# A change to a kernel

A Trainium2 kernel in raw Bass. Each change is traced through the code before it is run; then its result is given, and at the end why.

## The inputs

From the reference program:

~~~python
D_MODEL = 1024
BATCH = 1
SEQ = 256
DEPTH = 2
HEAD_DIM = 64
MOBA_HEADS = 4
MOBA_BLOCK = 256
MOBA_TOPK = 3
SWA_Q_HEADS = 4
SWA_KV_HEADS = 2
SWA_WINDOW = 128
DIFF_HEADS = 4
DIFF_V_DIM = 2 * HEAD_DIM
A_Q = MOBA_HEADS * HEAD_DIM
B_Q = SWA_Q_HEADS * HEAD_DIM
B_KV = SWA_KV_HEADS * HEAD_DIM
C_QK = DIFF_HEADS * 2 * HEAD_DIM
C_V = DIFF_HEADS * DIFF_V_DIM
N_BRANCH = 3
SPLIT_SIZES = (A_Q, A_Q, A_Q, B_Q, B_KV, B_KV, C_QK, C_QK, C_V, N_BRANCH * D_MODEL)
IN_COLS = A_Q * 3 + B_Q + 2 * B_KV + 2 * C_QK + C_V + N_BRANCH * D_MODEL
D_FF = 2816
FFN_HALF = 0.5
ROPE_THETA = 10000.0
Q_BLOCK = 128
EPS = 1e-6
NEG = -1e30
kernel_name = "hybrid_moba_swa_diff_macaron"
_drawn_inputs = setup_inputs
def setup_inputs(seed: int = 0) -> dict:
    key = jax.random.key(seed)
    ks = jax.random.split(key, 32)
    L, D, F, dh = DEPTH, D_MODEL, D_FF, HEAD_DIM
    def w(k, shape, fan_in):
        return jax.random.normal(k, shape, jnp.float32) * fan_in ** -0.5
    def gain(k, shape):
        return 1.0 + 0.02 * jax.random.normal(k, shape, jnp.float32)
    def small(k, shape, sc):
        return sc * jax.random.normal(k, shape, jnp.float32)
    return {
        "x": jax.random.normal(ks[0], (BATCH, SEQ, D), jnp.float32),
        "ffn1_norm": gain(ks[1], (L, D)),
        "ffn1_w_gate": w(ks[2], (L, D, F), D),
        "ffn1_w_up": w(ks[3], (L, D, F), D),
        "ffn1_w_down": w(ks[4], (L, F, D), F),
        "mix_norm": gain(ks[5], (L, D)),
        "w_in": w(ks[6], (L, D, IN_COLS), D),
        "moba_q_norm": gain(ks[7], (L, dh)),
        "moba_k_norm": gain(ks[8], (L, dh)),
        "swa_q_norm": gain(ks[9], (L, dh)),
        "swa_k_norm": gain(ks[10], (L, dh)),
        "swa_sinks": small(ks[11], (L, SWA_Q_HEADS), 0.5),
        "diff_q_norm": gain(ks[12], (L, dh)),
        "diff_k_norm": gain(ks[13], (L, dh)),
        "diff_lambda_q1": small(ks[14], (L, dh), 0.1),
        "diff_lambda_k1": small(ks[15], (L, dh), 0.1),
        "diff_lambda_q2": small(ks[16], (L, dh), 0.1),
        "diff_lambda_k2": small(ks[17], (L, dh), 0.1),
        "diff_subln": gain(ks[18], (L, DIFF_V_DIM)),
        "w_branch_a": w(ks[19], (L, A_Q, D), A_Q),
        "w_branch_b": w(ks[20], (L, B_Q, D), B_Q),
        "w_branch_c": w(ks[21], (L, C_V, D), C_V),
        "w_out": w(ks[22], (L, D, D), D),
        "ffn2_norm": gain(ks[23], (L, D)),
        "ffn2_w_gate": w(ks[24], (L, D, F), D),
        "ffn2_w_up": w(ks[25], (L, D, F), D),
        "ffn2_w_down": w(ks[26], (L, F, D), F),
    }
def setup_inputs(seed=0):
    import zlib
    import numpy as np
    out = dict(_drawn_inputs(seed))
    spreads = {}
    factors = {'ffn1_norm': 3.959,
     'moba_q_norm': 8.0,
     'moba_k_norm': 8.0,
     'swa_q_norm': 8.0,
     'swa_k_norm': 8.0,
     'swa_sinks': 200.0,
     'diff_q_norm': 5.961,
     'diff_k_norm': 5.378,
     'diff_subln': 14.348,
     'ffn2_norm': 5.393}
    for name, (base, spread) in spreads.items():
        noise = np.random.default_rng([zlib.crc32(name.encode()), seed]).standard_normal(out[name].shape)
        drawn = base * np.exp(spread * noise) if base else spread * noise
        out[name] = __import__('jax').numpy.asarray(drawn.astype(out[name].dtype))
    for name, factor in factors.items():
        out[name] = (out[name] * factor).astype(out[name].dtype)
    return out
~~~

## The kernel

This version passes the check below. Parts that the changes do not touch are left out, as marked.

~~~python
from contextlib import ExitStack
import numpy as np
import concourse.bass as bass
from concourse import mybir
F32 = mybir.dt.float32
F32R = mybir.dt.float32r
I32 = mybir.dt.int32
ALU = mybir.AluOpType
ACT = mybir.ActivationFunctionType
AXIS_X = mybir.AxisListType.X
P = 128
S = 256
HALVES = S // P
D = 1024
KB = D // P
F = 2816
FC = 256
CHUNKS = F // FC
DH = 64
DEPTH = 2
EPS = 1e-6
NEG = -1e30
SCALE = DH ** -0.5
LAM_INIT = [0.8 - 0.6 * float(np.exp(-0.3 * layer)) for layer in range(DEPTH)]
QA, KA, VA, QB, KBC, VB, QC, KC, VC, GATES = 0, 256, 512, 768, 1024, 1152, 1280, 1792, 2304, 2816
PROJ = [(QC, 512), (KC, 512), (VC, 512), (QA, 512), (VA, 512), (KBC, 256)] + [(GATES + 512 * g, 512) for g in range(6)]
RING = 6
FFN_PAIRS = CHUNKS * 6
PROJ_PAIRS = sum(width // 128 for _, width in PROJ)
BRANCH_PAIRS = KB
# ... lines 31 to 40 left out
ROPE_GAIN, LAM_VEC, SINK = 0, 6 * DH, 10 * DH
# ... lines 42 to 54 stand in the diff
    "gate_done": 2 * CHUNKS, "gate_up_done": 2 * CHUNKS, "gate_summed": 2 * CHUNKS, "gate_scaled": 2 * CHUNKS, "silu_ready": 2 * CHUNKS, "hidden_ready": 2 * CHUNKS,
# ... lines 56 to 62 stand in the diff
    "lambda_sums": 1, "lambda_exps": 1,
}
CREDIT = {"pair_used": RING, "low_ready": 2 * RING}
def ring_slots(items, mix_first, mix_items):
# ... lines 67 to 70 left out
    first = mix_first % RING
# ... lines 72 to 81 left out
def build(nc, a):
    ctx = ExitStack()
    with ctx:
        def sb(name, shape, dt=F32):
            return ctx.enter_context(nc.sbuf_tensor(name, shape, dt))
# ... lines 87 to 92 left out
        oT_high = sb("oT_high", [P, KB, S], F32R)
        oT_low = sb("oT_low", [P, KB, S], F32R)
        gates = sb("gates", [P, HALVES, 3 * D])
        values = sb("values", [P, HALVES, 896])
        o_nat = sb("o_nat", [P, HALVES, D])
# ... lines 98 to 100 left out
        qk_raw = [work[:, 1024 * b:1024 * b + 1024].rearrange("p (t c) -> p t c", t=HALVES) for b in range(2)]
        merged = work[:, :].rearrange("p (t c) -> p t c", t=HALVES)
        roped = o_nat[:, :, 0:512]
        scratch = sb("scratch", [P, HALVES, 512])
        probs_of = [sb(f"probs{n}", [P, 2, 384]) for n in range(2)]
        probsT = sb("probsT", [P, 2, 384])
        ident = sb("ident", [P, P])
# ... lines 108 to 116 left out
        norm_sq, norm_scale, neg_lam = (small[:, 1, n:n + 2] for n in (4, 6, 8))
        neg_half = small[:, 3, :]
        stats = sb("stats", [P, 6, 2, 4])
        row_max_of, neg_max_of, row_sum_of, inv_sum_of, sink_diff_of, sink_exp_of = (
            [stats[:, i, n] for n in range(2)] for i in range(6))
        banks = ctx.enter_context(nc.psum_tensor("bank", [P, 8, 512], F32))
        bank = [banks[:, b] for b in range(8)]
        sem = {name: ctx.enter_context(nc.semaphore(name)) for name in PER_LAYER}
# ... lines 125 to 138 left out
        block = ctx.enter_context(nc.Block())
        def qk_blocks(first, count):
            base, per_half, c0 = (0, 4, 0) if first < 8 else (8, 2, 1024) if first < 12 else (12, 2, 1536)
# ... lines 142 to 148 stand in the diff
        def quarter(half, cols):
            return bank[4 + half + 2 * cols]
        def gate(branch, n):
            half, cols = QUARTERS[n]
            c0 = branch * D + 512 * cols
            return gates[:, half, c0:c0 + 512]
# ... lines 155 to 161 stand in the diff
            return range(first, first + 4)
        def stage_tiles(stage):
            return (oT_high, oT_low) if stage == ST_O else (xT_high, xT_low)
        def banks_split(stage, group, n):
            return BANKS_BEFORE[stage] + 2 * group + n + 1
        def value(name, layer, k):
            return layer * PER_LAYER[name] + (k + CREDIT.get(name, 0))
# ... lines 169 to 171 left out
        def _(sp):
            def fill(layer, n, sources, n_reg=None):
                slot = FILL_SLOT[n]
                sp.wait_ge(sem["low_ready"], value("low_ready", layer, (0 if n_reg is None else n_reg) + 2 * FILL_BEFORE[n] + 2))
                sp.sem_inc(sp_waited, 1)
                for dst, src in sources(raw[:, slot]):
                    sp.dma_start(dst, src).then_inc(fill_landed[slot], 16)
# ... lines 179 to 193 left out
            def wide(w, layer, k0):
                def sources(slot):
                    v = slot.rearrange("p (k c) -> p k c", k=2)
                    for k in range(2):
                        yield v[:, k], w[bass.ds(layer, 1), (k0 + k) * P:(k0 + k + 1) * P, :].rearrange("o p c -> p (o c)")
                return sources
            def local_heads(w, layer):
                def sources(slot):
                    v = slot.rearrange("p (k c) -> p k c", k=2)
                    for t in range(2):
                        yield v[t * DH:t * DH + DH], w[bass.ds(layer, 1), 2 * t * DH:2 * t * DH + 2 * DH, :].rearrange(
                            "o (k d) c -> d (o k) c", d=DH)
                return sources
# ... lines 207 to 229 left out
            def first_rows(k0, landed):
                v = raw[:, FILL_SLOT[0]].rearrange("p (k g c) -> p k g c", k=4, g=2)
                for g, w in enumerate((a["ffn1_w_gate"], a["ffn1_w_up"])):
                    sp.dma_start(v[:, k0:k0 + 2, g], rows(w, 0, k0, 2, 0, FC)).then_inc(landed, 16)
# ... lines 234 to 237 left out
            for layer in range(DEPTH):
                ffn(layer, 0, a["ffn1_w_gate"], a["ffn1_w_up"], a["ffn1_w_down"])
                n = MIX0 // 2
                for c0, width in PROJ:
                    if width == 512:
                        fill(layer, n, proj(layer, c0, width, 0, 4))
                        fill(layer, n + 1, proj(layer, c0, width, 4, 4))
                        n += 2
# ... lines 246 to 254 stand in the diff
                ffn(layer, FFN2_0, a["ffn2_w_gate"], a["ffn2_w_up"], a["ffn2_w_down"])
            for n, (half, cols) in enumerate(QUARTERS):
                columns = slice(512 * cols, 512 * cols + 512)
                sp.wait_ge(sem["residual_done"], value("residual_done", DEPTH, n - 3))
# ... lines 259 to 273 stand in the diff
        def context_column(u):
            return 512 + P * u
        def context_block(u):
            return u - 4
        @block.gpsimd
        def _(pool):
# ... lines 280 to 283 left out
            pool.drain()
# ... lines 285 to 304 left out
            def scale_heads(layer, chunk):
                _, heads, scale0, parts = ROPE_HEADS[chunk]
                total, v = (small[:, k, 0:HALVES * heads].rearrange("p (t h) -> p t h", t=HALVES) for k in (4 + ROPE_CHUNKS[chunk] % 2, 2))
                pool.wait_ge(sem["head_totals"], value("head_totals", layer, ROPE_CHUNKS[chunk]))
                pool.sem_inc(pool_waited, 1)
                pool.drain()
                c0 = 0
                for _, count, is_q in parts:
                    scale, eps = (1.0, EPS * DH) if is_q else (1.0 / DH, EPS)
                    pool.tensor_scalar(v[:, :, c0:c0 + count], total[:, :, c0:c0 + count], scale, eps, ALU.mult, ALU.add)
                    c0 += count
                pool.drain()
                pool.tensor_tensor(head_scale[:, :, scale0:scale0 + heads], v,
                                   neg_half[:, 0:HALVES * heads].rearrange("p (t h) -> p t h", t=HALVES), ALU.pow
# ... lines 319 to 325 stand in the diff
                pool.drain()
                pool.tensor_tensor(r, v, neg_half[:, 0:HALVES * 4], ALU.pow).then_inc(sem["heads_scaled"], 1)
# ... lines 328 to 344 left out
                pool.drain().then_inc(sem["tables_ready"], 1)
# ... lines 346 to 351 left out
        def _(pe):
            def three_passes(out, left_high, left_low, slot, cols, start, stop, release=0):
                first = nc.tensor.matmul(out, left_high, w_high[:, slot, cols], start=start, stop=False)
# ... lines 355 to 419 left out
            def last_pairs(layer, p, high, low, kb, start, before_last=None, before=None, release=0, banks=quarter, count=2):
                pe.wait_ge(sem["low_ready"], value("low_ready", layer, p + count))
                for n, (half, cols) in enumerate(QUARTERS):
                    if before:
                        before(n)
                    if n == 3 and before_last:
                        before_last()
                    for k in range(count):
                        last = three_passes(banks(half, cols)[:, :], token(high, kb + k, half), token(low, kb + k, half),
                                            PAIR_SLOT[p + k], slice(cols * 512, cols * 512 + 512), start and k == 0, k == count - 1,
                                            release)
                        release = 0
                    last.then_inc(sem["product_done"], 1)
# ... lines 433 to 442 left out
            def ffn(layer, first, stage, turned, chunks_before, after):
# ... lines 444 to 449 left out
                    pe.wait_ge(sem["blocks_low"], value("blocks_low", layer, banks_split(stage, 0, 0)))
# ... lines 451 to 455 left out
                pe.wait_ge(sem["blocks_low"], value("blocks_low", layer, banks_split(stage, 0, 1)))
                turn_group(layer, stage, 1, x)
                gate_up_pair(layer, first + 1, 1)
                pe.wait_ge(sem["blocks_low"], value("blocks_low", layer, banks_split(stage, 1, 0)))
                gate_up_pair(layer, first + 2, 2)
                turn_row(layer, 3 if chunks_before else 1)
                pe.wait_ge(sem["blocks_low"], value("blocks_low", layer, banks_split(stage, 1, 1)))
                gate_up_pair(layer, first + 3, 3, early_gate=True)
                def chunk(i, j, opens):
                    p = first + 4 + 6 * j
                    done = i * 2 + (chunks_before + 1 + j)
# ... lines 467 to 476 left out
                done = chunks_before + CHUNKS
                pe.wait_ge(sem["hidden_low"], value("hidden_low", layer, done))
                last_pairs(layer, first + FFN_PAIRS - 2, oT_high, oT_low, 0, False, after)
            def proj_pair(layer, chunk, j, release):
                p = MIX0 + sum(width // 128 for _, width in PROJ[:chunk]) + j
                width = PROJ[chunk][1]
                per_pair = 1024 // width
                pe.wait_ge(sem["low_ready"], value("low_ready", layer, p + 1))
                for n in range(per_pair):
                    k = j * per_pair + n
                    for half in range(HALVES):
                        last = three_passes(bank[2 * (chunk % 2) + half][:, 0:width], token(xT_high, k, half),
                                            token(xT_low, k, half), PAIR_SLOT[p], slice(n * width, (n + 1) * width),
                                            k == 0, k == KB - 1, release)
                        release = 0
# ... lines 492 to 509 stand in the diff
                else:
                    pe.wait_ge(sem["residual_done"], value("residual_done", layer, 4))
                q32, k32 = qk_blocks(qb, 1), qk_blocks(kb, 1)
                for t in range(2):
                    rows = slice(DH * t, DH * t + DH)
                    nc.tensor.matmul(bank[4 + t][:, 0:P], q32[rows, 0:P], k32[rows, 0:P], start=True, stop=True)
                    last = nc.tensor.matmul(bank[4 + t][:, P:3 * P], q32[rows, P:S], k32[rows, :], start=True, stop=True)
                last.then_inc(sem["scores_done"], 1)
# ... lines 518 to 537 stand in the diff
                    last = nc.tensor.matmul(out[:, P:S], pT[:, 2 * P:3 * P], v[:, 1], start=False, stop=True)
                else:
# ... lines 540 to 546 stand in the diff
                chunk, j = 0, 0
                for m in range(PROJ_PAIRS):
                    if m == 1:
                        pe.wait_ge(sem["residual_done"], value("residual_done", layer, 4))
                        pe.wait_ge(sem["blocks_low"], value("blocks_low", layer, banks_split(ST_MIX, 0, 1)))
                        turn_group(layer, ST_MIX, 1, x)
                    if m in (0, 1):
# ... lines 554 to 573 stand in the diff
                    if j == 0 and chunk == 1:
                        pe.wait_ge(sem["blocks_low"], value("blocks_low", layer, banks_split(ST_MIX, 1, 1)))
                    proj_pair(layer, chunk, j, release=0 if j else 1 if chunk else 2)
                    j += 1
                    if j == PROJ[chunk][1] // 128:
# ... lines 579 to 589 stand in the diff
                    pe.wait_ge(sem["merged"], value("merged", layer, 6))
                    turn_group(layer, ST_MERGED, 0, merged)
                last_pairs(layer, p + 4, oT_high, oT_low, 4, True, turn_merged, quarter_free, release=2, count=4)
                p = OUT0
                def c_merged(n):
                    pe.wait_ge(sem["merged"], value("merged", layer, 5 + n))
                for k in range(KB - 2):
                    if k % 2 == 0:
                        pe.wait_ge(sem["blocks_low"], value("blocks_low", layer, banks_split(ST_MERGED, k // 4, k % 4 // 2)))
                    if k == 1:
                        pe.wait_ge(sem["blocks_low"], value("blocks_low", layer, banks_split(ST_MERGED, 0, 1)))
                        turn_group(layer, ST_MERGED, 1, merged)
                    wide_pair(layer, p + k, xT_high, xT_low, k, k == 0, release=4 if k == 0 else 0, before=c_merged if k == 0 else None)
                pe.wait_ge(sem["blocks_low"], value("blocks_low", layer, banks_split(ST_MERGED, 1, 1)))
# ... lines 604 to 625 left out
        def _(act):
# ... lines 627 to 719 left out
            def read_proj(layer, chunk):
# ... lines 721 to 727 stand in the diff
                    source, scale = bank[2 * (chunk % 2) + half], norm_scale[:, half:half + 1]
                    if chunk >= 6:
                        c0 = 512 * (chunk - 6)
                        last = act.activation(gates[:, half, c0:c0 + 512], source[:, :],
                                              ACT.Copy if chunk in SIGMOID_AT else ACT.Sigmoid, scale=scale)
# ... lines 733 to 739 stand in the diff
            def head_squares(layer, chunk):
# ... lines 741 to 747 stand in the diff
                first, count, _ = ROPE_TURNS[n]
# ... lines 749 to 752 left out
                last.then_inc(sem["rope_copied"], 1)
            def exps(layer, u):
                probs, neg_max, row_sum = probs_of[u % 2], neg_max_of[u % 2], row_sum_of[u % 2]
                act.wait_ge(sem["scores_masked"], value("scores_masked", layer, u + 1))
                for t in range(2):
                    for half, cols in ((0, slice(0, P)), (1, slice(P, 3 * P))):
                        n = 2 * t + half
                        last = act.activation(probs[:, t, cols], probs[:, t, cols], ACT.Exp, bias=neg_max[:, n:n + 1],
                                              accum_out=row_sum[:, n:n + 1])
                if UNITS[u][0] == "B":
                    last = act.activation(sink_exp_of[u % 2][:, :], sink_diff_of[u % 2][:, :], ACT.Exp)
# ... lines 764 to 780 stand in the diff
                    for chunk, end in enumerate(PROJ_END):
# ... lines 782 to 785 left out
                        act.activation(small[:, 1, 0:2], small[:, 0, 0:2], ACT.Exp).then_inc(sem["lambda_exps"], 1)
# ... lines 787 to 806 stand in the diff
                    for chunk, at in SIGMOID_AT.items():
                        if m == at:
                            v = gates[:, :, 512 * (chunk - 6):512 * (chunk - 5)]
                            act.drain()
                            act.activation(v, v, ACT.Sigmoid)
                    for group, at in enumerate(MERGED_AT):
                        if m == at:
# ... lines 814 to 822 left out
            act.drain().then_inc(gains_ready, 1)
# ... lines 824 to 836 left out
        def _(dve):
# ... lines 838 to 861 left out
                    last.then_inc(sem["blocks_low"], 1)
            def residual(layer, n, product, normed):
                half, cols = QUARTERS[n]
                dve.wait_ge(sem["product_done"], value("product_done", layer, product + n + 1))
# ... lines 866 to 926 left out
            def total_heads(layer, chunk):
                heads = ROPE_HEADS[chunk][1]
                total = small[:, 4 + ROPE_CHUNKS[chunk] % 2, 0:HALVES * heads]
                dve.wait_ge(sem["head_squares"], value("head_squares", layer, ROPE_CHUNKS[chunk]))
                dve.tensor_reduce(total.rearrange("p (t h) -> p t h", t=HALVES),
                                  scratch[:, :, 0:heads * DH].rearrange("p t (h d) -> p t h d", d=DH), axis=AXIS_X, op=ALU.add
                                  ).then_inc(sem["head_totals"], 1)
            def rope(layer, chunk, feed):
                buf, heads, scale0, parts = ROPE_HEADS[chunk]
                n = ROPE_CHUNKS[chunk] - 1
                h = DH // 2
                dve.drain()
                if chunk == 0:
                    dve.wait_ge(sem["tables_ready"], value("tables_ready", layer, 1))
                c0 = 0
                for table, count, _ in parts:
# ... lines 943 to 947 left out
                    dve.drain()
                    dve.tensor_tensor(v, v, rope_cos[:, table].unsqueeze(2).to_broadcast([P, HALVES, count, DH]), ALU.mult)
                    c0 += count
                feed()
# ... lines 952 to 965 stand in the diff
                    if not is_q:
                        dve.drain()
                        dve.wait_ge(sem["heads_scaled"], value("heads_scaled", layer, ROPE_CHUNKS[chunk]))
# ... lines 969 to 972 left out
                last.then_inc(sem["rope_done"], 1)
            def mask_scores(layer, u):
                kind = UNITS[u][0]
                probs, row_max, neg_max, sink_diff = (v[u % 2] for v in (probs_of, row_max_of, neg_max_of, sink_diff_of))
                dve.wait_ge(sem["scores_done"], value("scores_done", layer, u + 1))
                if u > 1:
                    dve.wait_ge(sem["probs_turned"], value("probs_turned", layer, u - 1))
                dve.sem_inc(dve_waited, 1)
                for t in range(2):
                    for half, cols in ((0, slice(0, P)), (1, slice(P, 3 * P))):
                        mask = masks[:, 1] if half == 0 else masks[:, 2:4] if kind == "B" else masks[:, 0:2]
                        out, source = probs[:, t, cols], bank[4 + t][:, cols]
                        if half:
                            out, source = (v.rearrange("p (b k) -> p b k", b=2) for v in (out, source))
                        dve.tensor_tensor_reduce(out=out, in0=source, in1=mask, scale=query_scale(u, t, half), scalar=-3e38,
                                                 op0=ALU.add, op1=ALU.max, accum_out=row_max[:, 2 * t + half:2 * t + half + 1])
                dve.drain()
                if kind == "B":
                    for t in range(2):
                        n = SINK + (u - 6) + 2 * t
                        v = row_max[:, 2 * t:2 * t + 2]
                        dve.tensor_scalar(v, v, params[:, n:n + 1], None, ALU.max)
                    dve.drain()
                    for t in range(2):
                        n = SINK + (u - 6) + 2 * t
                        dve.tensor_scalar(sink_diff[:, 2 * t:2 * t + 2], row_max[:, 2 * t:2 * t + 2], params[:, n:n + 1], -1.0,
                                          ALU.subtract, ALU.mult)
# ... lines 1000 to 1006 stand in the diff
                    dve.drain()
                    dve.tensor_tensor(neg_lam[:, 0:1], neg_lam[:, 1:2], small[:, 1, 0:1], ALU.subtract)
                dve.wait_ge(sem["exps_ready"], value("exps_ready", layer, u + 1))
                if kind == "B":
# ... lines 1011 to 1028 stand in the diff
                last.then_inc(sem["probs_ready"], 1)
# ... lines 1030 to 1036 stand in the diff
                total = small[:, 4, 0:HALVES * 4]
                dve.tensor_reduce(total.rearrange("p (t h) -> p t h", t=HALVES),
                                  scratch[:, :, :].rearrange("p t (h d) -> p t h d", d=P), axis=AXIS_X, op=ALU.add
                                  ).then_inc(sem["head_totals"], 1)
# ... lines 1041 to 1055 stand in the diff
                dve.wait_ge(sem["product_done"], value("product_done", layer, 12 + n + 1))
                dve.tensor_tensor(scratch[:, n % 2], quarter(*QUARTERS[n])[:, :], gate(2, n), ALU.mult)
                dve.drain()
                dve.tensor_tensor(merged_quarter(n), merged_quarter(n), scratch[:, n % 2], ALU.add).then_inc(sem["merged"], 1)
            def mixing(layer):
# ... lines 1061 to 1063 left out
                def feed():
                    nonlocal due
# ... lines 1066 to 1077 stand in the diff
                            feed()
# ... lines 1079 to 1081 left out
                    if m == SUBLN_AT + 2:
# ... lines 1083 to 1098 stand in the diff
                        merge_c(layer, 2)
# ... lines 1100 to 1148 left out
~~~

## The check

Each version is built for the chip and then run in the instruction-level simulator with its race detector on. The run must end, and the outputs must be finite and agree with the reference within bounds. A version can fail by a data race, a semaphore race, a deadlock, NaN or inf, wrong values, a read of memory that it has not written, or a refusal by the build. The simulator fills memory that was never written with NaN and refuses most reads of bytes that still belong to an earlier tile.

## Change 1, to the kernel above

~~~diff
--- before.py
+++ after.py
@@ -42,13 +42,12 @@
 PARAMS = SINK + 4
 GAIN_ROWS = (3 * KB + 1) * DEPTH
 ST_FFN1, ST_MIX, ST_O, ST_MERGED, ST_FFN2 = range(5)
-UNITS = [("C", h, 4 + h, 16 + 3 * h) for h in range(4)] + [("A", 8 + j, 10 + j, 28 + 3 * j) for j in range(2)] \
-    + [("B", 12 + j, 14, 34 + 3 * j) for j in range(2)]
-ROPE_TURNS = [(0, 4, 10), (4, 4, 15), (8, 4, 25), (12, 3, 31)]
-O_TURN = 37
+SLOTS = [16, 20, 24, 27, 30, 33, 36, 39, 42, 45]
+UNITS = [("C", h, 4 + h) for h in range(4)] + [("A", 8 + j, 10 + j) for j in range(2)] + [("B", 12 + j, 14) for j in range(2)]
+ROPE_TURNS = [(0, 4, 10), (4, 4, 15), (8, 4, 25), (12, 3, 34)]
+O_TURN = 42
 SILU_AT, ROW_AT = 4, 2
 WARM_BEFORE, WARM_AFTER = 8, 6
-TURN_AFTER, CONTEXT_AFTER = 4, 5
 PER_LAYER = {
     "pair_used": PAIRS, "high_ready": PAIRS, "low_ready": PAIRS,
     "blocks_turned": 18, "blocks_high": 18, "blocks_low": 18,
@@ -56,7 +55,7 @@
     "hidden_high": 2 * CHUNKS, "hidden_low": 2 * CHUNKS, "up_summed": 2 * CHUNKS, "rest_copied": 4 * CHUNKS, "row_turned": 2, "row_ready": 2,
     "product_done": 24, "residual_done": 12, "merged": 8,
     "squares_ready": 3, "norm_ready": 3,
-    "proj_done": len(PROJ), "proj_read": len(PROJ), "head_squares": 5, "head_totals": 6, "heads_scaled": 6, "tables_ready": 1, "rope_done": 5,
+    "proj_done": len(PROJ), "proj_read": len(PROJ), "head_squares": 4, "head_totals": 5, "heads_scaled": 5, "tables_ready": 1, "rope_done": 4,
     "rope_turned": 4, "rope_copied": 4,
     "scores_done": 8, "scores_masked": 8, "exps_ready": 8, "probs_ready": 8, "probs_turned": 8,
     "probs_copied": 8, "context_done": 8, "context_read": 8, "context_high": 4, "subln_squares": 1, "subln_ready": 1,
@@ -142,7 +141,7 @@
             half, n = divmod(first - base, per_half)
             return gates[:, half, c0 + n * S:c0 + (n + count) * S]
         BANKS_BEFORE = {ST_FFN1: 0, ST_MIX: 4, ST_O: 8, ST_MERGED: 10, ST_FFN2: 14}
-        GROUP_BANKS = {ST_FFN1: (4, 5, 6, 7), ST_MIX: (2, 3, 2, 3), ST_O: (6, 7, 6, 7), ST_MERGED: (2, 3, 2, 3), ST_FFN2: (4, 5, 6, 7)}
+        GROUP_BANKS = {ST_FFN1: (4, 5, 6, 7), ST_MIX: (2, 3, 2, 3), ST_O: (4, 5, 4, 5), ST_MERGED: (2, 3, 2, 3), ST_FFN2: (4, 5, 6, 7)}
         def hT(tile, buf):
             return tile[:, 2 * buf:2 * buf + 2]
         QUARTERS = [(0, 0), (1, 0), (0, 1), (1, 1)]
@@ -155,7 +154,7 @@
         def merged_quarter(n):
             half, cols = QUARTERS[n]
             return merged[:, half, 512 * cols:512 * cols + 512]
-        def a_quarter(half, cols):
+        def b_quarter(half, cols):
             return bank[half + 2 * cols]
         def group_blocks(stage, group):
             first = 4 if stage == ST_O else 4 * group
@@ -246,9 +245,10 @@
                     else:
                         fill(layer, n, proj(layer, c0, width, 0, 8))
                         n += 1
-                fill(layer, n, local_heads(a["w_branch_b"], layer))
-                n += 1
-                for w, k0 in ((a["w_branch_a"], 0), (a["w_branch_c"], 0), (a["w_branch_c"], 2),
+                fill(layer, n, wide(a["w_branch_a"], layer, 0))
+                fill(layer, n + 1, local_heads(a["w_branch_b"], layer))
+                n += 2
+                for w, k0 in ((a["w_branch_c"], 0), (a["w_branch_c"], 2),
                               (a["w_out"], 0), (a["w_out"], 2), (a["w_out"], 4), (a["w_out"], 6)):
                     fill(layer, n, wide(w, layer, k0))
                     n += 1
@@ -259,15 +259,15 @@
                 sp.dma_start(a["out"][0, half * P:half * P + P, columns], x[:, half, columns]).then_inc(stored, 16)
             sp.wait_ge(stored, 16 * 4)
         PROJ_END = np.cumsum([width // 128 for _, width in PROJ]) - 1
-        ROPE_CHUNKS = {0: 1, 1: 2, 3: 3, 4: 4, 5: 5}
-        SQUARES_AT = {0: 9, 1: 13, 3: 21, 4: 28, 5: 32}
-        ROPE_AT = {0: 10, 1: 14, 3: 22, 4: 29, 5: 33}
+        ROPE_CHUNKS = {0: 1, 1: 2, 3: 3, 4: 4}
+        SQUARES_AT = {0: 9, 1: 13, 3: 21, 4: 28}
+        ROPE_AT = {0: 10, 1: 14, 3: 23, 4: 31}
         SIGMOID_AT = {6: 44, 7: 45, 8: 46, 9: 47}
-        SUBLN_AT = 35
+        SUBLN_AT = 39
         LAMBDA_AT = 15
-        MERGE_B_AT, MERGE_A_AT, MERGE_C_AT, MERGED_AT = 52, 54, 55, (56, 60)
+        MERGE_A_AT, MERGE_B_AT, MERGE_C_AT, MERGED_AT = 52, 54, 55, (56, 60)
         ROPE_HEADS = {0: (0, 8, 0, [(0, 8, True)]), 1: (1, 8, 8, [(1, 8, False)]), 3: (0, 8, 16, [(2, 4, True), (3, 4, False)]),
-                      4: (1, 4, 24, [(4, 4, True)]), 5: (0, 2, 28, [(5, 2, False)])}
+                      4: (1, 6, 24, [(4, 4, True), (5, 2, False)])}
         def query_scale(u, t, half):
             h = {"C": 2 * u + t, "A": 16 + 2 * (u - 4) + t, "B": 24 + (u - 6) + 2 * t}[UNITS[u][0]]
             return head_scale[:, half, h:h + 1]
@@ -319,7 +319,7 @@
                                    ).then_inc(sem["heads_scaled"], 1)
             def scale_context(layer):
                 total, v, r = (small[:, k, 0:HALVES * 4] for k in (4, 2, 7))
-                pool.wait_ge(sem["head_totals"], value("head_totals", layer, 6))
+                pool.wait_ge(sem["head_totals"], value("head_totals", layer, 5))
                 pool.sem_inc(pool_waited, 1)
                 pool.drain()
                 pool.tensor_scalar(v, total, 1.0 / P, EPS, ALU.mult, ALU.add)
@@ -492,18 +492,19 @@
                 last.then_inc(sem["proj_done" if k == KB - 1 else "pair_used"], 1)
             def rope_turn(layer, n):
                 first, count, _ = ROPE_TURNS[n]
-                pe.wait_ge(sem["rope_done"], value("rope_done", layer, (1, 2, 3, 5)[n]))
+                pe.wait_ge(sem["rope_done"], value("rope_done", layer, n + 1))
                 if n > 0:
                     pe.wait_ge(sem["rope_copied"], value("rope_copied", layer, n))
                 if n >= 2:
-                    pe.wait_ge(sem["context_read"], value("context_read", layer, {2: 2, 3: 4}[n]))
+                    pe.wait_ge(sem["probs_copied"], value("probs_copied", layer, {2: 2, 3: 5}[n]))
+                    pe.wait_ge(sem["context_read"], value("context_read", layer, {2: 1, 3: 4}[n]))
                 for b in range(count):
                     for half in range(HALVES):
                         last = nc.tensor.transpose(bank[6 + b // 2][:, (b % 2) * S + half * P:(b % 2) * S + half * P + P],
                                                    roped[:, half, (b + (n == 3)) * P:(b + (n == 3) + 1) * P], ident[:, :])
                 last.then_inc(sem["rope_turned"], 1)
             def scores(layer, u):
-                kind, qb, kb, _ = UNITS[u]
+                kind, qb, kb = UNITS[u]
                 pe.wait_ge(sem["rope_copied"], value("rope_copied", layer, {"C": 2, "A": 3, "B": 4}[kind]))
                 if u > 0:
                     pe.wait_ge(sem["scores_masked"], value("scores_masked", layer, u))
@@ -518,20 +519,21 @@
             def turn_probs(layer, u):
                 kind = UNITS[u][0]
                 pe.wait_ge(sem["probs_ready"], value("probs_ready", layer, u + 1))
-                if u > 0:
-                    pe.wait_ge(sem["context_read"], value("context_read", layer, u))
-                if u == 6:
-                    pe.wait_ge(sem["blocks_low"], value("blocks_low", layer, banks_split(ST_O, 0, 1)))
-                pe.wait_ge(sem["rope_copied"], value("rope_copied", layer, sum(pos < UNITS[u][3] + TURN_AFTER for _, _, pos in ROPE_TURNS)))
+                pe.wait_ge(sem["rope_copied"], value("rope_copied", layer, sum(pos < SLOTS[u + 1] for _, _, pos in ROPE_TURNS)))
                 for t in range(1 if kind == "C" else 2):
                     for b in range(3):
-                        last = nc.tensor.transpose(bank[6 + t][:, b * P:(b + 1) * P], probs_of[u % 2][:, t, b * P:(b + 1) * P], ident[:, :])
+                        n = 3 * t + b
+                        last = nc.tensor.transpose(bank[6 + n // 4][:, n % 4 * P:n % 4 * P + P], probs_of[u % 2][:, t, b * P:(b + 1) * P], ident[:, :])
                 last.then_inc(sem["probs_turned"], 1)
             def context(layer, u):
                 kind = UNITS[u][0]
                 pe.wait_ge(sem["probs_copied"], value("probs_copied", layer, u + 1))
+                if u > 0:
+                    pe.wait_ge(sem["context_read"], value("context_read", layer, u))
+                pe.wait_ge(sem["rope_copied"], value("rope_copied", layer, sum(pos < SLOTS[u + 2] for _, _, pos in ROPE_TURNS)))
+                out = bank[7][:, S:2 * S]
                 if kind == "C":
-                    out, c0 = bank[7], 384 + u * P
+                    c0 = 384 + u * P
                     pT, v = probsT[:, 0], values[:, :, c0:c0 + P]
                     nc.tensor.matmul(out[:, 0:P], pT[:, 0:P], v[:, 0], start=True, stop=True)
                     nc.tensor.matmul(out[:, P:S], pT[:, P:2 * P], v[:, 0], start=True, stop=False)
@@ -540,7 +542,7 @@
                     for half, queries, keys in ((0, slice(0, S), slice(0, S)), (1, slice(P, S), slice(S, S + P))):
                         for t in range(2):
                             c0 = (2 * (u - 4) + t) * DH if kind == "A" else 256 + t * DH
-                            last = nc.tensor.matmul(bank[6][t * DH:t * DH + DH, queries], values[:, half, c0:c0 + DH], probsT[:, t, keys],
+                            last = nc.tensor.matmul(out[t * DH:t * DH + DH, queries], values[:, half, c0:c0 + DH], probsT[:, t, keys],
                                                     start=half == 0, stop=half == 1)
                 last.then_inc(sem["context_done"], 1)
             def mixing(layer):
@@ -554,20 +556,18 @@
                         pe.wait_ge(sem["blocks_low"], value("blocks_low", layer, banks_split(ST_MIX, 0, m)))
                     if m in (2, 3):
                         pe.wait_ge(sem["blocks_low"], value("blocks_low", layer, banks_split(ST_MIX, 1, m - 2)))
-                    for u, (_, _, _, pos) in enumerate(UNITS):
-                        if m == pos:
-                            scores(layer, u)
-                    for u, (_, _, _, pos) in enumerate(UNITS):
-                        if m == pos + TURN_AFTER:
-                            turn_probs(layer, u)
-                        if m == pos + CONTEXT_AFTER:
-                            context(layer, u)
+                    if m in SLOTS[:8]:
+                        scores(layer, SLOTS.index(m))
+                    if m in SLOTS[2:]:
+                        context(layer, SLOTS.index(m) - 2)
+                    if m in SLOTS[1:9]:
+                        turn_probs(layer, SLOTS.index(m) - 1)
                     for n, (_, _, pos) in enumerate(ROPE_TURNS):
                         if m == pos:
                             rope_turn(layer, n)
                     if m == O_TURN:
                         pe.wait_ge(sem["subln_ready"], value("subln_ready", layer, 1))
-                        pe.wait_ge(sem["context_read"], value("context_read", layer, 6))
+                        pe.wait_ge(sem["scores_masked"], value("scores_masked", layer, 8))
                         turn_group(layer, ST_O, 0, o_nat)
                     if j == 0 and chunk >= 2:
                         pe.wait_ge(sem["proj_read"], value("proj_read", layer, chunk - 1))
@@ -579,11 +579,17 @@
                         chunk, j = chunk + 1, 0
             def branches(layer):
                 p = BRANCH0
-                pe.wait_ge(sem["scores_masked"], value("scores_masked", layer, 8))
-                pe.wait_ge(sem["context_read"], value("context_read", layer, 8))
-                last_pairs(layer, p, oT_high, oT_low, 2, True, release=1)
+                pe.wait_ge(sem["context_read"], value("context_read", layer, 6))
+                def heads_quarter_free(n):
+                    if n == 0:
+                        pe.wait_ge(sem["blocks_low"], value("blocks_low", layer, banks_split(ST_O, 0, 1)))
+                    if n == 2:
+                        pe.wait_ge(sem["probs_copied"], value("probs_copied", layer, 8))
+                    if n == 3:
+                        pe.wait_ge(sem["context_read"], value("context_read", layer, 8))
+                last_pairs(layer, p, oT_high, oT_low, 0, True, before=heads_quarter_free, release=1)
                 pe.wait_ge(sem["proj_read"], value("proj_read", layer, len(PROJ)))
-                last_pairs(layer, p + 2, oT_high, oT_low, 0, True, release=2, banks=a_quarter)
+                last_pairs(layer, p + 2, oT_high, oT_low, 2, True, release=2, banks=b_quarter)
                 def quarter_free(n):
                     pe.wait_ge(sem["merged"], value("merged", layer, n + 1))
                 def turn_merged():
@@ -721,7 +727,7 @@
                 act.wait_ge(sem["proj_done"], value("proj_done", layer, chunk + 1))
                 if chunk == 0:
                     act.wait_ge(sem["norm_ready"], value("norm_ready", layer, 2))
-                done = {3: 1, 4: 2, 5: 3}.get(chunk)
+                done = {3: 1, 4: 2}.get(chunk)
                 if done:
                     act.wait_ge(sem["rope_done"], value("rope_done", layer, done))
                 for half in range(HALVES):
@@ -733,7 +739,7 @@
                         continue
                     parts = {0: [(qk_raw[0], 0, 0, 512)], 1: [(qk_raw[1], 0, 0, 512)], 2: [(values, 384, 0, 512)],
                              3: [(qk_raw[0], 0, 0, 512)], 4: [(values, 0, 0, 256), (qk_raw[1], 0, 256, 256)],
-                             5: [(qk_raw[0], 0, 0, 128), (values, 256, 128, 128)]}[chunk]
+                             5: [(qk_raw[1], 256, 0, 128), (values, 256, 128, 128)]}[chunk]
                     for tile, to, c0, width in parts:
                         last = act.activation(tile[:, half, to:to + width], source[:, c0:c0 + width], ACT.Copy, scale=scale)
                 last.then_inc(sem["proj_read"], 1)
@@ -741,7 +747,7 @@
                 buf, heads, _, _ = ROPE_HEADS[chunk]
                 act.drain()
                 if chunk:
-                    act.wait_ge(sem["rope_done"], value("rope_done", layer, {1: 1, 3: 2, 4: 3, 5: 4}[chunk]))
+                    act.wait_ge(sem["rope_done"], value("rope_done", layer, {1: 1, 3: 2, 4: 3}[chunk]))
                 act.activation(scratch[:, :, 0:heads * DH], qk_raw[buf][:, :, 0:heads * DH], ACT.Square
                                ).then_inc(sem["head_squares"], 1)
             def copy_rope(layer, n):
@@ -764,17 +770,22 @@
                 last.then_inc(sem["exps_ready"], 1)
             def copy_probs(layer, u):
                 act.wait_ge(sem["probs_turned"], value("probs_turned", layer, u + 1))
-                for t in range(1 if UNITS[u][0] == "C" else 2):
-                    last = act.activation(probsT[:, t], bank[6 + t][:, 0:3 * P], ACT.Copy)
+                flat = probsT[:, :, :].rearrange("p t k -> p (t k)")
+                for first, b, width in ((0, 6, 3 * P),) if UNITS[u][0] == "C" else ((2 * S, 7, S), (0, 6, 2 * S)):
+                    last = act.activation(flat[:, first:first + width], bank[b][:, 0:width], ACT.Copy)
                 last.then_inc(sem["probs_copied"], 1)
             def read_context(layer, u):
                 act.wait_ge(sem["context_done"], value("context_done", layer, u + 1))
+                if u + 1 < 8 and UNITS[u + 1][0] != "C":
+                    act.wait_ge(sem["probs_turned"], value("probs_turned", layer, u + 2))
                 if UNITS[u][0] == "C":
                     c0 = context_column(u)
-                    act.activation(o_nat[:, :, c0:c0 + P], bank[7][:, 0:S].rearrange("p (t c) -> p t c", t=2), ACT.Copy
-                                   ).then_inc(sem["context_read"], 1)
+                    for half in range(HALVES):
+                        last = act.activation(o_nat[:, half, c0:c0 + P], bank[7][:, S + half * P:S + half * P + P], ACT.Copy,
+                                              scale=inv_sum_of[u % 2][:, half:half + 1])
+                    last.then_inc(sem["context_read"], 1)
                 else:
-                    act.activation(oT_high[:, context_block(u), :], bank[6][:, 0:S], ACT.Copy).then_inc(sem["context_high"], 1)
+                    act.activation(oT_high[:, context_block(u), :], bank[7][:, S:2 * S], ACT.Copy).then_inc(sem["context_high"], 1)
             def mixing(layer):
                 norm_turned(layer, ST_MIX, G_MIX, 4)
                 for m in range(4, FFN2_0 - MIX0 + 4):
@@ -787,20 +798,18 @@
                     for n, (_, _, pos) in enumerate(ROPE_TURNS):
                         if m == pos + RING - 1:
                             copy_rope(layer, n)
-                    for u, (_, _, _, pos) in enumerate(UNITS):
-                        if m == pos + TURN_AFTER + RING - 1:
-                            copy_probs(layer, u)
-                        if m == pos + CONTEXT_AFTER + RING - 1:
-                            read_context(layer, u)
-                    for u, (_, _, _, pos) in enumerate(UNITS):
-                        if m == pos + RING:
-                            exps(layer, u)
+                    if m - (RING - 1) in SLOTS[2:]:
+                        read_context(layer, SLOTS.index(m - (RING - 1)) - 2)
+                    if m - (RING - 1) in SLOTS[1:9]:
+                        copy_probs(layer, SLOTS.index(m - (RING - 1)) - 1)
+                    if m - RING in SLOTS[:8]:
+                        exps(layer, SLOTS.index(m - RING))
                     for chunk, at in SQUARES_AT.items():
                         if m == at:
                             head_squares(layer, chunk)
                     if m == SUBLN_AT:
                         act.drain()
-                        act.wait_ge(sem["rope_done"], value("rope_done", layer, 5))
+                        act.wait_ge(sem["rope_done"], value("rope_done", layer, 4))
                         act.activation(scratch[:, :, :], o_nat[:, :, 512:1024], ACT.Square).then_inc(sem["subln_squares"], 1)
                     if m == O_TURN + RING - 1:
                         blocks_high(layer, ST_O, 0, G_SUBLN)
@@ -952,14 +961,16 @@
                 dve.drain()
                 if 0 < n < 4:
                     dve.wait_ge(sem["rope_turned"], value("rope_turned", layer, n))
-                out0 = P + 4 * DH if chunk == 5 else 0
+                out0 = P if chunk == 4 else 0
                 if chunk == 4:
                     for half in range(HALVES):
                         out = roped[:, half, P:P + 4 * DH].rearrange("p (b a d) -> p a b d", b=2, a=2)
                         v, w = (t[:, half, 0:4 * DH].rearrange("p (a b d) -> p a b d", a=2, b=2) for t in (qk_raw[buf], scratch))
-                        last = dve.tensor_tensor(out, v, w, ALU.add)
+                        dve.tensor_tensor(out, v, w, ALU.add)
+                    last = dve.tensor_tensor(roped[:, :, P + 4 * DH:P + 6 * DH], qk_raw[buf][:, :, 4 * DH:6 * DH],
+                                             scratch[:, :, 4 * DH:6 * DH], ALU.add)
                 else:
-                    last = dve.tensor_tensor(roped[:, :, out0:out0 + heads * DH], qk_raw[buf][:, :, 0:heads * DH],
+                    last = dve.tensor_tensor(roped[:, :, 0:heads * DH], qk_raw[buf][:, :, 0:heads * DH],
                                              scratch[:, :, 0:heads * DH], ALU.add)
                 c0 = 0
                 for _, count, is_q in parts:
@@ -1000,7 +1011,7 @@
                 dve.tensor_scalar(neg_max[:, :], row_max[:, :], -1.0, None, ALU.mult).then_inc(sem["scores_masked"], 1)
             def normalise(layer, u):
                 kind = UNITS[u][0]
-                probs, row_sum, inv_sum, sink_exp = (v[u % 2] for v in (probs_of, row_sum_of, inv_sum_of, sink_exp_of))
+                probs, row_sum, inv_sum, sink_exp, ratio = (v[u % 2] for v in (probs_of, row_sum_of, inv_sum_of, sink_exp_of, sink_diff_of))
                 if u == 0:
                     dve.wait_ge(sem["lambda_exps"], value("lambda_exps", layer, 1))
                     dve.tensor_tensor(neg_lam[:, 1:2], small[:, 1, 1:2], gains_all[:, layer, LAM_INIT_AT:LAM_INIT_AT + 1], ALU.subtract)
@@ -1011,18 +1022,14 @@
                     dve.tensor_tensor(row_sum[:, :], row_sum[:, :], sink_exp[:, :], ALU.add)
                     dve.drain()
                 last = dve.reciprocal(inv_sum[:, :], row_sum[:, :])
+                dve.drain()
                 if kind == "C":
-                    dve.drain()
-                    dve.tensor_scalar(inv_sum[:, 2:4], inv_sum[:, 2:4], neg_lam[:, 0:1], None, ALU.mult)
+                    dve.scalar_tensor_tensor(ratio[:, 0:2], inv_sum[:, 2:4], neg_lam[:, 0:1], row_sum[:, 0:2], ALU.mult, ALU.mult)
                     dve.drain()
                     for half, cols in ((0, slice(0, P)), (1, slice(P, 3 * P))):
-                        dve.tensor_scalar(probs[:, 1, cols], probs[:, 1, cols], inv_sum[:, 2 + half:3 + half], None, ALU.mult)
-                    dve.drain()
-                    for half, cols in ((0, slice(0, P)), (1, slice(P, 3 * P))):
-                        last = dve.scalar_tensor_tensor(probs[:, 0, cols], probs[:, 0, cols], inv_sum[:, half:half + 1],
-                                                        probs[:, 1, cols], ALU.mult, ALU.add)
+                        last = dve.scalar_tensor_tensor(probs[:, 0, cols], probs[:, 1, cols], ratio[:, half:half + 1],
+                                                        probs[:, 0, cols], ALU.mult, ALU.add)
                 else:
-                    dve.drain()
                     for t in range(2):
                         for half, cols in ((0, slice(0, P)), (1, slice(P, 3 * P))):
                             last = dve.tensor_scalar(probs[:, t, cols], probs[:, t, cols], inv_sum[:, 2 * t + half:2 * t + half + 1], None, ALU.mult)
@@ -1030,7 +1037,9 @@
             def context_low(layer, u):
                 block = context_block(u)
                 dve.wait_ge(sem["context_high"], value("context_high", layer, u - 3))
-                dve.tensor_tensor(oT_low[:, block, :], bank[6][:, 0:S], oT_high[:, block, :].bitcast(F32), ALU.subtract
+                if u + 1 < 8:
+                    dve.wait_ge(sem["probs_copied"], value("probs_copied", layer, u + 2))
+                dve.tensor_tensor(oT_low[:, block, :], bank[7][:, S:2 * S], oT_high[:, block, :].bitcast(F32), ALU.subtract
                                   ).then_inc(sem["context_read"], 1)
             def total_context(layer):
                 dve.wait_ge(sem["subln_squares"], value("subln_squares", layer, 1))
@@ -1041,15 +1050,15 @@
             def subln(layer):
                 v = o_nat[:, :, 512:1024].rearrange("p t (h d) -> p t h d", d=P)
                 r = small[:, 7, 0:HALVES * 4].rearrange("p (t h) -> p t h", t=HALVES).unsqueeze(3).to_broadcast([P, HALVES, 4, P])
-                dve.wait_ge(sem["heads_scaled"], value("heads_scaled", layer, 6))
+                dve.wait_ge(sem["heads_scaled"], value("heads_scaled", layer, 5))
                 dve.tensor_tensor(v, v, r, ALU.mult).then_inc(sem["subln_ready"], 1)
+            def merge_a(layer, n):
+                dve.wait_ge(sem["product_done"], value("product_done", layer, 4 + n + 1))
+                dve.tensor_tensor(merged_quarter(n), quarter(*QUARTERS[n])[:, :], gate(0, n), ALU.mult
+                                  ).then_inc(sem["merged"], 1)
             def merge_b(layer, n):
-                dve.wait_ge(sem["product_done"], value("product_done", layer, 4 + n + 1))
-                dve.tensor_tensor(merged_quarter(n), quarter(*QUARTERS[n])[:, :], gate(1, n), ALU.mult
-                                  ).then_inc(sem["merged"], 1)
-            def merge_a(layer, n):
                 dve.wait_ge(sem["product_done"], value("product_done", layer, 8 + n + 1))
-                dve.tensor_tensor(scratch[:, n % 2], a_quarter(*QUARTERS[n])[:, :], gate(0, n), ALU.mult)
+                dve.tensor_tensor(scratch[:, n % 2], b_quarter(*QUARTERS[n])[:, :], gate(1, n), ALU.mult)
                 dve.drain()
                 dve.tensor_tensor(merged_quarter(n), merged_quarter(n), scratch[:, n % 2], ALU.add)
             def merge_c(layer, n):
@@ -1066,12 +1075,10 @@
                     low(layer, MIX0 + due)
                     due += 1
                 for m in range(4, FFN2_0 - MIX0 + 4):
-                    for u, (_, _, _, pos) in enumerate(UNITS):
-                        if m == pos + 6:
-                            normalise(layer, u)
-                    for u, (_, _, _, pos) in enumerate(UNITS):
-                        if m == pos + 5:
-                            mask_scores(layer, u)
+                    if m - RING in SLOTS[:8]:
+                        normalise(layer, SLOTS.index(m - RING))
+                    if m - (RING - 1) in SLOTS[:8]:
+                        mask_scores(layer, SLOTS.index(m - (RING - 1)))
                     for chunk, at in ROPE_AT.items():
                         if m == at:
                             total_heads(layer, chunk)
@@ -1083,16 +1090,15 @@
                         subln(layer)
                     if m == O_TURN + RING - 1:
                         blocks_low(layer, ST_O, 0, G_SUBLN)
-                    for u, (kind, _, _, pos) in enumerate(UNITS):
-                        if m == pos + CONTEXT_AFTER + RING - 1 and kind != "C":
-                            context_low(layer, u)
-                    if m == MERGE_B_AT:
+                    if m - (RING - 1) in SLOTS[6:]:
+                        context_low(layer, SLOTS.index(m - (RING - 1)) - 2)
+                    if m == MERGE_A_AT:
                         dve.wait_ge(sem["proj_read"], value("proj_read", layer, len(PROJ)))
                         for n in range(4):
+                            merge_a(layer, n)
+                    if m == MERGE_B_AT:
+                        for n in range(4):
                             merge_b(layer, n)
-                    if m == MERGE_A_AT:
-                        for n in range(4):
-                            merge_a(layer, n)
                         for n in range(2):
                             merge_c(layer, n)
                     if m == MERGE_C_AT:
~~~

### Trace

1. Hunks in diff order.
- `SLOTS` replaces unit positions; `ROPE_TURNS` last 31 to 34; `O_TURN` 37 to 42.
- `head_squares`, `head_totals`, `heads_scaled`, `rope_done` counts each lose one.
- `ST_O` goes from banks 6,7 to 4,5; `a_quarter` becomes `b_quarter` (banks 0-3).
- sp: `w_branch_a` filled before `w_branch_b`.
- Chunk 5 rope folds into chunk 4 (`qk_raw[1]` columns 256:384); `SUBLN_AT` 39; merges swap.
- pool: `head_totals` wait 5.
- pe: `rope_turn`, `turn_probs`, `context`, slot loop, `branches` waits.
- act: `read_proj`, `head_squares`, `copy_probs`, `read_context`, slot loop.
- dve: `rope`, `normalise` with `ratio`, `context_low`, merges, slot loop.

2. Pair numbers. `PROJ` gives 5*4 + 2 + 6*4 = 46 pairs, m = 0..45. `PROJ_END` is 3, 7, 11, 15, 19, 21, 25, 29, 33, 37, 41, 45. `SLOTS[2:]` ends at 45, so `context(7)` is issued on the last trip. `scores` runs at 16, 20, 24, 27, 30, 33, 36, 39 for u = 0..7. Before the change B units stood at 34 and 37.

3. Does turning six blocks into banks 6 and 7 match the copy? n = 0..3 fill bank 6 columns 0:512, n = 4, 5 fill bank 7 columns 0:256. `flat` is written at 0:512 from bank 6 and 512:768 from bank 7. That is t*384 + b*128 throughout; the layout matches.

4. Can bank 7 be touched by two engines? At slot 36 the PE issues `context(4)` into columns 256:512, then `turn_probs(5)` into 0:256. `read_context(4)` waits for `probs_turned` 6, so both PE writes are over. ACT then runs `copy_probs(5)`; `context_low(4)` waits for `probs_copied` 6. `context(5)` waits for `context_read` 5. For C the turn uses bank 6 only. `rope_turn(3)` at 34 follows slot 33 (`context(3)`, `turn_probs(4)`) and waits for `probs_copied` 5 and `context_read` 4. Closed.

5. Is `probsT` overwritten early? ACT issues `read_context(u-1)`, which waits for `context_done` u, before `copy_probs(u)`. The Trainium skill states that ScalarE is strict FIFO. Closed.

6. `ratio` arithmetic: inv_s1 * neg_lam * s0, then p1 * ratio + p0, later scaled by `inv_sum[:, half]`. This equals p0/s0 + neg_lam*p1/s1. `inv_sum_of[u % 2]` is rewritten by `normalise(u+2)`, which waits for `exps_ready` u+3; `exps(u+2)` comes on ACT at SLOTS[u+2]+6, after `read_context(u)` at +5. `sink_diff_of` is free while the kind is C. Drains stand between dependent DVE operations. Closed.

7. Rope of chunk 4: queries land in `roped` columns 128:384, keys in 384:512; `rope_turn(3)` reads blocks 1..3. Chunk 5 writes `qk_raw[1]` columns 256:384 after chunk 4 on the same ACT queue, and squares run at 28, behind chunk 5's end of 21. Counts: four ropes plus one context total give `head_totals` 5. Closed.

8. Branches. The A product uses `quarter`: banks 4, 5, 6, 7. n = 0 waits for `blocks_low` 8+0+1+1 = 10, clearing banks 4 and 5; n = 2 waits for `probs_copied` 8 for bank 6; n = 3 waits for `context_read` 8 for bank 7. The B product uses banks 0-3 after all `proj_read`. Weight order matches the fills. Merge A takes `product_done` 5..8 and gate 0, merge B 9..12 and gate 1. ST_O at 42 waits for `scores_masked` 8, and `scores(7)` was at 39. No cycle: `context_read` 8 comes at loop position 50, which needs pair 44 used, before the branches.

9. Does later slotting break a buffer whose lifetime rested on the old positions? `qk_blocks` puts the query and key blocks inside `gates`: blocks 0-7 in columns 0:1024, 8-11 in 1024:1536, and with `(12, 2, 1536)` block 12 in half 0 columns 1536:1792, block 13 in half 0 1792:2048, block 14 in half 1 1536:1792. `read_proj` writes `gates[:, half, c0:c0 + 512]` with `c0 = 512 * (chunk - 6)`. So ACT overwrites the blocks as gate chunks arrive.

10. Chunk 6 (columns 0:512) waits for `proj_done` of pair 25; scores 0 and 1 were at 16 and 20. Chunk 7 (512:1024) waits for pair 29; scores 2 and 3 were at 24 and 27. Chunk 8 (1024:1536) waits for pair 33; `scores(5)` is issued at m = 33 ahead of `proj_pair`. The Trainium skill (TensorE page) says matmuls complete in program order, so `proj_done` covers all of these.

11. Chunk 9 writes columns 1536:2048 in both halves. It waits for `proj_done` 10, carried by pair 37. `scores(7)` now stands at m = 39 and reads `qk_blocks(13, 1)`, gates half 0 columns 1792:2048, and `qk_blocks(14, 1)`, half 1 columns 1536:1792. Those matmuls are behind pair 37 and pair 38 in the PE queue, so `proj_done` 10 does not cover them. In the old code `scores(7)` was at m = 37, ahead of that pair.

12. Does another ACT wait cover it? The exact trip of `read_proj` is left out; squares of chunks 0, 1 and 3 at 9, 13, 21 (end + 6) must follow their reads, so with one offset chunk 9 is read by m = 43. ACT waits by then: `exps(6)` at 42 takes `scores_masked` 7, only unit 6; `read_context(4)` and `copy_probs(5)` at 41 take `probs_turned` 6, from PE slot 36. Ring reuse at m = 43 concerns pair 37, released by pair 38's first matmul. First evidence of `scores(7)` on ACT is `read_context(5)` at 44 (`context_done` 6, PE slot 39). The printed waits of `read_proj` (`proj_done`, `norm_ready` for chunk 0, `rope_done` for chunks 3 and 4) add nothing for chunk 9.

13. Is the reverse order enforced? `scores(7)` waits for `rope_copied` 4 and `scores_masked` 7, neither being the gate read. The PE requires `proj_read` 10 only when chunk 11 starts, at m = 42. So the ACT write and the PE read of the same SBUF bytes are unordered either way.

14. Weighing: bank sharing, probability layout, ratio and merge order hold. The unordered pair is ACT's write of `gates` columns 1536:2048 against the PE's `scores(7)` read. It could also spoil values, but the race detector meets the missing order first. The remaining doubt is the unseen trip of `read_proj`. The forecast is a data race.

Verdict before the run: it fails with a data race (chance of passing: 12 in 100).

### Result

The version failed with a data race.

~~~text
RaceCondition: Single-core race (core 0)
WRITE(gates) without proper synchronization with prior op READ(gates) which is PE instruction #1612, but this WRITE is only synchronized with PE instructions through #1599.
Prior Instruction I-2729 :  PE Matmult wait:S[scores_masked]>=7 out=[dt.float32@bank_set+2048:[[4096, 128], [1, 128]]] in=[dt.float32@gates_set+4608:[[6144, 64], [1, 128]], dt.float32@gates_set+1792:[[6144, 64], [1, 128]]] start_tensor_calc=True stop_tensor_calc=True tile_size=(64, 128) tile_position=(0, 0) 
Current Instruction I-8081 : ACT Activation wait:S[proj_done]>=10 out=[dt.float32@gates_set+1536:[[6144, 128], [1, 512]]] in=[dt.float32@bank_set+1024:[[4096, 128], [1, 512]], 0, dt.float32@small_set+22:[[128, 128], [1, 1]], 0] func=ActivationFunctionType.Copy 
~~~

## Trying a fix

Step 11 found it. ACT I-8081, chunk 9 of `read_proj`, has only `proj_done` 10, PE through #1599. I-2729 is #1612, `scores(7)`: `gates` +4608 is block 14, +1792 block 13. `SLOTS[7]` at 39 outlived pair 37. ACT must wait for that read's own count, `scores_done` 8; `SLOTS` can stay.

~~~diff
--- before.py
+++ after.py
@@ -728,4 +728,6 @@
                 if chunk == 0:
                     act.wait_ge(sem["norm_ready"], value("norm_ready", layer, 2))
+                if chunk == 9:
+                    act.wait_ge(sem["scores_done"], value("scores_done", layer, 8))
                 done = {3: 1, 4: 2}.get(chunk)
                 if done:
~~~

`scores_done` 8 is raised by the last matmul of `scores(7)`, so both halves of chunk 9 are written after every read of blocks 12 to 14. The risk is a cycle: `scores(7)` needs `scores_masked` 7 from DVE trip 41 and `rope_copied` 4 from ACT trip 39. The read of chunk 9 likely stands at trip 43, behind both. The PE needs `proj_read` 10 only at m = 42. A second, hidden fault remains possible. Chance of passing: 85 in 100.

The patched version passed the check.

The pass confirms that `scores_done` 8 orders chunk 9's write after `scores(7)` and brings no deadlock; the patched version was not run on a chip. The patch cures the fault and gives up the overlap of that write with `scores(7)`. "ACT must wait" is too strong: issuing `scores(7)` ahead of pair 37 would also give the order, though no run tested that. Trip 43 rests on left-out lines and stays a guess.

## Why change 1 failed

Of the PE's work, a semaphore raised by a matmul covers only what comes up to the instruction that raises it, as the code and the message show. Before the change unit 7 stood at 34 + 3 = 37, ahead of pair 37's matmuls, so the wait of chunk 9 covered its reads.

A chip is exposed too: the Trainium skill's architecture page says that engines synchronize only through semaphores, so ACT may overwrite the keys or queries first.

The trace in hindsight. Steps 9 to 11 decided it, and they hold. Step 12 rested on left-out lines: "chunk 9 is read by m = 43" is inferred from end + 6 for chunks 0, 1 and 3. The message settles the ordering, since ACT was synchronised with the PE only through #1599, but not the trip. The earlier closures on bank 7, the `ratio` arithmetic and the branch order fit the pass of the patched version, which keeps those lines.

To carry over. When a schedule change moves a reader of a buffer that other data later reuses, recompute which semaphore values the overwriting engine waits for before its write, and check that at least one of them is raised by the moved read itself or by work that is ordered after that read.
